# A change to a kernel

A Trainium2 kernel in raw Bass. Each change is traced through the code before it is run; then its result is given, and at the end why.

## The inputs

From the reference program:

~~~python
D_MODEL = 1024
BATCH = 1
SEQ = 256
DEPTH = 1
DEC_BATCH = 8
DEC_SEQ = 1
PAST_LEN = 2048
PAGE_SIZE = 128
N_HEADS = 16
QK_NOPE = 64
QK_ROPE = 32
QK_DIM = QK_NOPE + QK_ROPE
V_HEAD = 64
Q_LORA = 384
KV_LORA = 256
ROPE_THETA = 10000.0
CONV_CH = 1024
CONV_WIDTH = 31
CONV_BUF = CONV_WIDTH - 1
D_FF = 2816
N_BRANCH = 2
N_MOD = 9
Q_BLOCK = 128
EPS = 1e-6
IN_COLS = Q_LORA + KV_LORA + QK_ROPE + 2 * CONV_CH + N_BRANCH * D_MODEL
kernel_name = 'hybrid_mla_conformer_conv_macaron_step'
~~~

The reference program's inputs, by name, type and shape:

~~~text
x_prompt: float32 [1, 256, 1024]
x_sample: float32 [8, 1, 1024]
c_prompt: float32 [1, 1024]
c_sample: float32 [8, 1024]
cache_kv_latent: float32 [160, 128, 256]
cache_k_rope: float32 [160, 128, 32]
state_conv: float32 [8, 30, 1024]
page_table: int32 [8, 16]
w_ada: float32 [1024, 9216]
b_ada: float32 [9216]
g_norm_ffn1: float32 [1024]
w_ffn1_in: float32 [1024, 5632]
w_ffn1_out: float32 [2816, 1024]
g_norm_mix: float32 [1024]
w_in: float32 [1024, 4768]
g_q_lat: float32 [384]
w_uq: float32 [384, 16, 96]
g_q_head: float32 [96]
g_kv_lat: float32 [256]
w_uk: float32 [256, 16, 64]
w_uv: float32 [256, 16, 64]
g_k_head: float32 [96]
w_attn_out: float32 [16, 64, 1024]
w_dw: float32 [31, 1024]
b_dw: float32 [1024]
g_conv_norm: float32 [1024]
b_conv_norm: float32 [1024]
w_conv_out: float32 [1024, 1024]
w_out: float32 [1024, 1024]
g_norm_ffn2: float32 [1024]
w_ffn2_in: float32 [1024, 5632]
w_ffn2_out: float32 [2816, 1024]
~~~

## The kernel

This version passes the check below. Parts that the changes do not touch are left out, as marked.

~~~python
from contextlib import ExitStack
import numpy as np
import concourse.bass as bass
from concourse import mybir
F32 = mybir.dt.float32
F32R = mybir.dt.float32r
I32 = mybir.dt.int32
ALU = mybir.AluOpType
ACT = mybir.ActivationFunctionType
AX_X = mybir.AxisListType.X
ds = bass.ds
P = 128
D = 1024
KT = D // P
SEQ = 256
NB = 8
T = SEQ + NB
NT = 3
TILES = [(0, 128), (128, 128), (256, NB)]
H = 16
NOPE, ROPE, VH = 64, 32, 64
QK = NOPE + ROPE
QL, KL = 384, 256
LAT = QL + KL + ROPE
LT = (QL + KL) // P
FF = 2816
# ... lines 27 to 37 left out
SLOT = 1024
Q_FFN1_IN, Q_FFN1_OUT, Q_QKV, Q_UQV, Q_GATE, Q_AO, Q_CO, Q_WO, Q_FFN2_IN, Q_FFN2_OUT, Q_END = (
    0, 11, 17, 21, 25, 29, 31, 33, 35, 46, 52)
Q_GLU = (19, 20, 23, 24)
GLU_BANKS = ((4, 6), (4, 6), (0, 2), (2, 6))
LAT_BANK = 0
UQ_BANKS = ((2, 3, 4), (5, 6, 7), (0, 1, 2))
# ... lines 45 to 51 left out
ADA_BANK = [6, 2] * 5 + [6, 7, 6, 7, 6, 7, 3, 7]
# ... lines 53 to 55 left out
SF1, CF1, GF1, SM, CM, GM, SF2, CF2, GF2 = range(NMOD)
V_ADA, V_G1, V_GM, V_G2, V_BDW, V_GCN, V_BCN, V_GQH, V_GKH, V_N = 0, 72, 80, 88, 96, 104, 112, 120, 121, 122
# ... lines 58 to 63 stand in the diff
TAPS_FIRST = (2, 3, 3, 0, 2, 3, 0, 3, 3, 0, 3, 3, 0, 2, 2, 2)
GATE_PAGES = (3, 6, 9, 12)
# ... lines 66 to 87 left out
        self.eng, self.sem, self.n, self.i, self.step = eng, sem, 0, None, 0
    def done(self, ins):
        ins.then_inc(self.sem, 1)
        self.n += 1
    def value(self):
        return self.n if self.i is None else self.i * self.step + self.n
    def wait(self):
        self.eng.wait_ge(self.sem, self.value())
    def loop(self, i, step):
        self.i, self.step, self.at = i, step, self.n
# ... lines 98 to 100 left out
def decoder_layer(nc, x, out):
    ctx = ExitStack()
    with ctx:
        def sem(name):
            return ctx.enter_context(nc.semaphore(name))
        base = [1152]
        def sb(name, shape, dt=F32, at=None):
            size = 4 * int(np.prod(shape[1:]))
            size = (size + 31) // 32 * 32
            if at is None:
                at = base[0]
                base[0] += size
            assert at + size <= 229344, (name, at, size)
            return nc.alloc_sbuf_tensor_at(name, shape, dt, offset=at)
        ring = base[0]
        raw = sb("raw", [P, 4, SLOT])
        wH = sb("wH", [P, 4, SLOT], F32R)
        wL = sb("wL", [P, 4, SLOT], F32R)
# ... lines 119 to 124 left out
        epsc = sb("epsc", [P, 1])
        vecT = sb("vecT", [P, V_N])
        gbc = sb("gbc", [P, B_N])
# ... lines 128 to 137 left out
        ident = const[:, C_ID:C_ID + P]
        sel = const[:, C_SEL:C_SEL + H]
        W = base[0]
        X = W + 25088 + 17088
# ... lines 142 to 148 left out
        wukF = sb("wukF", [P, 2, D], at=X + 41152)
# ... lines 150 to 171 left out
        o = X
        lat = sb("lat", [P, NT, LAT], at=o)
# ... lines 174 to 180 stand in the diff
        krT = sb("krT", [P, 2, P], at=o + 12544)
        nsum = sb("nsum", [P, 2, NPG, H], at=o + 13568)
        krq = sb("krq", [P, NPG, ROPE], at=o + 15616)
        ssr = sb("ssr", [P, 2, NPG], at=o + 17664)
# ... lines 185 to 192 stand in the diff
        o += 32768
# ... lines 194 to 199 stand in the diff
        kTH = sb("kTH", [P, 2, KL], F32R, at=o)
        kTL = sb("kTL", [P, 2, KL], F32R, at=o + 2048)
# ... lines 202 to 216 left out
        kvTn = sb("kvTn", [P, 2, NB], at=o); o += 64
        krTn = sb("krTn", [ROPE, NB], at=o); o += 32
        qnT = sb("qnT", [P, H // 2, NB], at=o); o += 256
        qrT = sb("qrT", [P, H, NB], at=o); o += 512
        olat = sb("olat", [P, 2, H, NB], at=o); o += 1024 + 160
        krope = sb("krope", [P, NT, ROPE], at=o); o += 384
        ss6 = sb("ss6", [P, 6], at=o); o += 32
        ri6 = sb("ri6", [P, 6], at=o); o += 32
# ... lines 225 to 231 stand in the diff
        mx = sb("mx", [P, 2, H], at=o); o += 128
        rl = sb("rl", [P, 2, H], at=o)
# ... lines 234 to 238 left out
        junk = u[:, :, :].rearrange("p a b -> p (a b)")
# ... lines 240 to 242 left out
        SCORES = [(0, 0), (2, 320)]
        PS = ctx.enter_context(nc.psum_tensor("PS", [P, 8, 512], F32))
# ... lines 245 to 258 left out
        w_in = [sem(f"w_in{k}") for k in range(4)]
        w_hi, w_lo, w_used = sem("w_hi"), sem("w_lo"), sem("w_used")
        g_free = sem("g_free")
        sq_sum = sem("sq_sum")
        sq_done, ssq_ps, root_done, un_done, uh_done, u_ready = map(
# ... lines 264 to 269 stand in the diff
            ["lat", "k0", "k1", "k2", "wuk", "kt0", "kt1", "samples", "qabs",
             "qt0", "snew", "qt1", "zst"])}
        BY_ACT = {n: i + 1 for i, n in enumerate(
            ["k0", "k1", "k2", "v", "uq0", "uq1", "uq2", "wuk", "kt0", "kt1", "qabs", "qt0", "qt1"])}
        BY_DVE = {n: i + 1 for i, n in enumerate(["lat"])}
        def filled(eng, n):
            eng.wait_ge(use_ps, FILLED[n])
        def read(eng, n):
            eng.wait_ge(*((use_act, BY_ACT[n]) if n in BY_ACT else (use_dve, BY_DVE[n])))
        latH_done, latL_done, zst_done = sem("latH_done"), sem("latL_done"), sem("zst_done")
        new_sb = sem("new_sb")
        ss6_set, tok_ready, tok_sq, tok_ss, tok_root, tok_done = map(
            sem, ["ss6_set", "tok_ready", "tok_sq", "tok_ss", "tok_root", "tok_done"])
# ... lines 283 to 304 left out
        block = ctx.enter_context(nc.Block())
        def wview(w):
# ... lines 307 to 315 stand in the diff
                             ).then_inc(w_in[k], 16)
            def put(dst, src):
                sp.dma_start(dst, src).then_inc(written, 16)
# ... lines 319 to 360 left out
            def ffn_in(q0, w, first=False):
                v = wview(w)
                def quad(j, first=False, between=()):
                    for k in range(4):
                        col = (k // 2) * FF + 256 * j
# ... lines 366 to 379 left out
            def ffn_out(q0, w, between=()):
                v = wview(w)
                for n in range(24):
                    k0, k1 = OUT_KTS[n % 6]
                    col = 256 * (n // 6)
# ... lines 385 to 388 left out
            def pair_stage(q0, v, col0, pairs):
                with sp.Fori(0, pairs // 2) as i:
                    for n in range(4):
                        col = col0 + 512 * i + 256 * (n // 2)
                        chunk(q0 + i, n, v[:, 4 * (n % 2):4 * (n % 2) + 4, ds(col, 256)], 4, 256)
            ffn_in(Q_FFN1_IN, x["w_ffn1_in"], first=True)
            ffn_out(Q_FFN1_OUT, x["w_ffn1_out"],
                    [(i, c, min(n + c, 23)) for i, n in ((7, 7), (8, 10), (9, 14), (10, 16), (11, 20), (12, 23)) for c in range(4)])
# ... lines 397 to 417 stand in the diff
                if t < 2:
                    put(out["kv_latent_prompt"][0, t0:t0 + n, :], kv)
                    put(out["k_rope_prompt"][0, t0:t0 + n, :], kr)
                else:
# ... lines 422 to 428 stand in the diff
            def gate_quad(i):
                for n in range(4):
                    col = gate_col + 512 * i + 256 * (n // 2)
                    chunk(Q_GATE + i, n, win[:, 4 * (n % 2):4 * (n % 2) + 4, ds(col, 256)], 4, 256)
            sp.wait_ge(w_lo, 4 * Q_GATE)
            ada_load(ADA_FFN)
            sp.wait_ge(w_used, 4 * Q_GATE)
# ... lines 436 to 460 left out
            sp.wait_ge(w_used, 4 * Q_CO)
            ada_load(ADA_ATTN + 1)
            wo = wview(x["w_out"])
            for i in range(2):
                for n in range(4):
                    col = 512 * i + 256 * (n % 2)
# ... lines 467 to 469 left out
            for half in range(2):
                c = slice(512 * half, 512 * half + 512)
                for t, (t0, n) in ((0, TILES[0]), (2, TILES[2])) if half else enumerate(TILES):
                    sp.wait_ge(fin_sb, NT * half + min(t, NT - 1 - half) + 1)
# ... lines 474 to 481 left out
        def _(pool):
            nc.gpsimd.memset(vrow[:, :], 0.0).then_inc(memz, 1)
            nc.gpsimd.memset(ones[:, :], 1.0).then_inc(memz, 1)
            nc.gpsimd.memset(epsc[:, :], EPS).then_inc(memz, 1)
            nc.gpsimd.memset(zbuf[:, :, 0:CW - 1], 0.0).then_inc(memz, 1)
            def early_sum(n):
                for kt in range(1, SUMMED[n] + 1):
                    pool.wait_ge(sq_done, KT * n + kt + 1)
                    nc.gpsimd.tensor_tensor(u[:, 0, :], u[:, 0, :], u[:, kt, :], ALU.add).then_inc(sq_sum, 1)
                    pool.wait_ge(sq_sum, sum(SUMMED[:n]) + kt)
            early_sum(0)
# ... lines 493 to 498 stand in the diff
            own = Own(pool, own_pool)
            g = nc.gpsimd
# ... lines 501 to 512 left out
            def conv_sum(f_):
# ... lines 514 to 516 left out
                else:
                    pool.wait_ge(ysum_done, f_)
                    g.tensor_tensor(ysum[:, :], ysum[:, :], u[:, f_, :], ALU.add).then_inc(ysum_done, 1)
            pool.wait_ge(st_sb, 4)
            sample_rows(0)
            for b in range(NB):
# ... lines 523 to 526 left out
                nc.gpsimd.tensor_tensor(krq[:, :, :], kr, kr, ALU.mult).then_inc(kr_sq, 1)
# ... lines 528 to 536 left out
            for kt in range(1, KT):
                pool.wait_ge(ysq_done, kt + 1)
                g.tensor_tensor(mrg[:, 0, :], mrg[:, 0, :], mrg[:, kt, :], ALU.add).then_inc(ysq_sum, 1)
# ... lines 540 to 542 left out
        def _(act):
            own = Own(act, own_act)
            f = nc.scalar.activation
            def ahead(q, k, width=SLOT):
                act.wait_ge(w_used, 4 * q + k + 1)
                hi(q + 1, k, width)
            def hi(q, k, width):
                act.wait_ge(w_in[k], 16 * q + 16)
                f(wH[:, k, 0:width], raw[:, k, 0:width], ACT.Copy).then_inc(w_hi, 1)
            act.wait_ge(memz, 1)
            for name, at in (("g_q_lat", B_GQL), ("g_kv_lat", B_GKL), ("g_q_head", B_GQH), ("g_k_head", B_GKH)):
                z = x[name].rearrange("(r n) -> r n", r=1)
                act.dma_start(grow[0:1, at:at + z.shape[1]], z).then_inc(in_gain, 16)
            for name, r in (("b_ada", V_ADA), ("g_norm_ffn1", V_G1), ("g_norm_mix", V_GM), ("g_norm_ffn2", V_G2),
                            ("b_dw", V_BDW), ("g_conv_norm", V_GCN), ("b_conv_norm", V_BCN)):
                z = x[name].rearrange("(r n) -> r n", n=P)
                act.dma_start(vrow[r:r + z.shape[0], :], z).then_inc(in_vec, 16)
            for name, r in (("g_q_head", V_GQH), ("g_k_head", V_GKH)):
                act.dma_start(vrow[r:r + 1, 0:QK], x[name].rearrange("(r n) -> r n", r=1)).then_inc(in_vec, 16)
# ... lines 562 to 566 left out
            def squares(n, kts=range(KT)):
                for kt in kts:
                    f(u[:, kt, :], h[:, kt, :], ACT.Square).then_inc(sq_done, 1)
            def root(n, bank):
                act.wait_ge(ssq_ps, n + 1)
                f(rs[:, :], PS[:, bank, 0:T], ACT.Sqrt, bias=epsc[:, :], scale=1.0 / D).then_inc(root_done, 1)
            def shifted(n):
                act.wait_ge(un_done, 9 * n + 1)
                f(uH[:, :, SEQ:T], u[:, :, SEQ:T], ACT.Copy).then_inc(uh_done, 1)
                shift = (SF1, SM, SF2)[n]
                for kt in range(KT):
                    act.wait_ge(un_done, 9 * n + kt + 2)
                    f(uH[:, kt, 0:SEQ], u[:, kt, 0:SEQ], ACT.Identity,
                      bias=mod[:, KT * shift + kt, 0:1]).then_inc(uh_done, 1)
# ... lines 581 to 585 left out
            f(wdw[:, :, :].rearrange("p a b -> p (a b)"), PS[:, 7, 200:200 + KT * CW], ACT.Copy).then_inc(vec_sb, 1)
# ... lines 587 to 624 left out
            root(1, 2)
            shifted(1)
# ... lines 627 to 638 stand in the diff
            def gate(j):
                for m in range(2):
                    act.wait_ge(prod_done, FT + 2 * j + m + 1)
                    f(gsg[:, m, :], PS[:, GLU_BANKS[j][1] + m, 0:T], ACT.Sigmoid).then_inc(sg_done, 1)
            def latent_hi():
                filled(act, "lat")
                f(latH[:, 3:5, 0:SEQ], PS[:, LAT_BANK, :].rearrange("p (a n) -> p a n", a=2), ACT.Copy).then_inc(latH_done, 1)
                f(latH[:, 0:2, 0:SEQ], PS[:, LAT_BANK + 1, :].rearrange("p (a n) -> p a n", a=2), ACT.Copy).then_inc(latH_done, 1)
                f(latH[:, 2, 0:SEQ], PS[:, LAT_BANK + 2, 0:SEQ], ACT.Copy)
                f(latH[:, :, SEQ:T], PS[:, LAT_BANK + 2, SEQ:SEQ + LT * NB].rearrange("p (a n) -> p a n", a=LT), ACT.Copy
                  ).then_inc(latH_done, 1)
# ... lines 650 to 676 stand in the diff
                  ACT.Copy, scale=scale).then_inc(use_act, 1)
            ahead(Q_GLU[0], 0)
            ahead(Q_GLU[0], 1)
# ... lines 680 to 683 left out
            act.wait_ge(in_wuk, 16)
            f(wukH, wukF[:, :, :], ACT.Copy).then_inc(wukh_done, 1)
# ... lines 686 to 700 stand in the diff
                i_ = f(vtok[:, :, 512 * n:512 * n + 512], PS[:, V_BANKS[n]:V_BANKS[n] + 2, :], ACT.Copy)
# ... lines 702 to 709 stand in the diff
            ahead(Q_UQV + 1, 1)
            query_rows(1)
            ahead(Q_UQV + 1, 2)
            query_rows(2)
            ahead(Q_UQV + 1, 3)
            filled(act, "wuk")
            f(wukT[:, :, :].rearrange("p a b -> p (a b)"), PS[:, 4:8, :].rearrange("p a b -> p (a b)"),
# ... lines 717 to 723 stand in the diff
            ahead(Q_GLU[2], 1)
            gate(2)
            head_root(NT + 1, P)
# ... lines 727 to 730 left out
            act.wait_ge(w_used, 4 * Q_GLU[3] + 2)
# ... lines 732 to 736 left out
            i_.then_inc(use_act, 1)
            act.wait_ge(use_act, BY_ACT["qabs"])
            f(qaH[:, :, :, :], qabs[:, :, :, :], ACT.Copy).then_inc(qah_done, 1)
# ... lines 740 to 746 left out
            def state_columns(i):
                act.wait_ge(st_ps, i + 1)
                for n in range(2):
                    f(stbuf[:, 4 * n:4 * n + 4, 4 * i:4 * i + 4, :].rearrange("p f b t -> p f (b t)"),
                      PS[:, 6 + n, 0:480].rearrange("p (f c) -> p f c", f=4), ACT.Copy).then_inc(st_sb, 1)
            def turned(hd):
# ... lines 753 to 755 left out
                f(pTs[:, hd % 2, :], PS[:, 2 + hd % 2, 0:384], ACT.Copy).then_inc(pT_sb, 1)
# ... lines 757 to 769 left out
            def page_hi(pg, n):
# ... lines 771 to 774 left out
                f(kTH[:, n % 2, :], PS[:, 0, 0:KL], ACT.Copy).then_inc(kTH_done, 1)
            def page_sq(pg, n, s, b):
# ... lines 777 to 780 left out
                bank, c = SCORES[s]
# ... lines 782 to 787 left out
            def norm_roots(b, s):
                act.wait_ge(norm_sum, b + 1)
                f(nsum[:, s, :, :], nsum[:, s, :, :], ACT.Sqrt, bias=epsc[:, :], scale=1.0 / QK).then_inc(norm_root, 1)
# ... lines 791 to 850 left out
            for kt in range(KT):
                act.wait_ge(yn_done, kt + 1)
                f(u[:, kt, :], u[:, kt, :], ACT.Silu, scale=vecT[:, V_GCN + kt:V_GCN + kt + 1],
                  bias=vecT[:, V_BCN + kt:V_BCN + kt + 1]).then_inc(ysilu_done, 1)
# ... lines 855 to 892 left out
        def _(dve):
# ... lines 894 to 907 left out
            def scales(n):
                part, g = ((CF1, V_G1), (CM, V_GM), (CF2, V_G2))[n]
# ... lines 910 to 943 left out
            def mod_columns(i):
# ... lines 945 to 951 left out
                dve.sem_inc(mod_done, 1)
# ... lines 953 to 993 left out
            def residual(m, b, gate, g):
# ... lines 995 to 1004 left out
                v.tensor_tensor(hs, hs, tmp8[:, :, :], ALU.add).then_inc(g_free, 1)
            def ffn_out(q0, g0, gate, last):
                for n in range(24):
                    if n % 6 == 5:
                        dve.wait_ge(w_used, 4 * q0 + n + 1)
# ... lines 1010 to 1019 left out
            dve.sem_inc(ah_done, 2)
# ... lines 1021 to 1029 left out
            prenorm(1)
            mod_columns(12)
            v.memset(ss6[:, :], 1.0).then_inc(ss6_set, 1)
# ... lines 1033 to 1038 stand in the diff
            def rotate(dst, src, t, n, heads):
                half = ROPE // 2
                cos = const[0:n, C_ROPE + 64 * t:C_ROPE + 64 * t + 32]
                sin = const[0:n, C_ROPE + 64 * t + 32:C_ROPE + 64 * t + 64]
                a, b_ = ropet[0:n, 0, 0:heads, :], ropet[0:n, 1, 0:heads, :]
                def bc(z):
                    return z.unsqueeze(1).to_broadcast([n, heads, z.shape[1]])
                own.done(v.tensor_tensor(a, src, bc(cos), ALU.mult))
                own.done(v.tensor_tensor(b_[:, :, 0:half], src[:, :, half:ROPE], bc(sin[:, 0:half]), ALU.mult))
                own.done(v.tensor_tensor(b_[:, :, half:ROPE], src[:, :, 0:half], bc(sin[:, half:ROPE]), ALU.mult))
                own.wait()
                return v.tensor_tensor(dst, a, b_, ALU.add)
            for i, t in enumerate((2, 0, 1)):
# ... lines 1052 to 1064 stand in the diff
            own.done(v.tensor_copy(kvn[0:NB, :], lat[0:NB, 2, QL:QL + KL]))
            def gated(j):
                dve.wait_ge(w_used, 4 * Q_GLU[j] + 4)
                for m in range(2):
                    dve.wait_ge(sg_done, FT + 2 * j + m + 1)
                    i_ = v.tensor_tensor(zbuf[:, 2 * j + m, CW - 1:CW - 1 + T], gsg[:, m, :],
                                         PS[:, GLU_BANKS[j][0] + m, 0:T], ALU.mult)
                    i_.then_inc(prod_done, 1)
                dve.wait_ge(prod_done, FT + 2 * j + 4)
# ... lines 1074 to 1110 stand in the diff
                filled(dve, "samples")
                own.done(v.tensor_copy(qnT[:, :, :], PS[:, 4, 0:64].rearrange("p (a b) -> p a b", b=NB)))
                own.done(v.tensor_copy(qrT[:, :, :], PS[:, 4, 64:192].rearrange("p (a b) -> p a b", b=NB)))
                own.wait()
                dve.sem_inc(rest_sb, 1)
                dve.wait_ge(memz, 5)
                for j in range(4):
                    a = slice(32 * j, 32 * j + 32)
                    own.done(v.tensor_copy(qbd[a, :, j, :].rearrange("p b h -> p h b"), qrT[a, :, :]))
                own.wait()
                dve.sem_inc(rest_sb, 1)
# ... lines 1122 to 1125 left out
            v.tensor_tensor(latL[:, 3:5, 0:SEQ], PS[:, LAT_BANK, :].rearrange("p (a n) -> p a n", a=2),
                            latH[:, 3:5, 0:SEQ].bitcast(F32), ALU.subtract).then_inc(latL_done, 1)
            dve.wait_ge(latH_done, 2)
            v.tensor_tensor(latL[:, 0:2, 0:SEQ], PS[:, LAT_BANK + 1, :].rearrange("p (a n) -> p a n", a=2),
                            latH[:, 0:2, 0:SEQ].bitcast(F32), ALU.subtract).then_inc(latL_done, 1)
            dve.wait_ge(latH_done, 3)
            v.tensor_tensor(latL[:, 2, 0:SEQ], PS[:, LAT_BANK + 2, 0:SEQ], latH[:, 2, 0:SEQ].bitcast(F32), ALU.subtract
                            ).then_inc(latL_done, 1)
            v.tensor_tensor(latL[:, :, SEQ:T], PS[:, LAT_BANK + 2, SEQ:SEQ + LT * NB].rearrange("p (a n) -> p a n", a=LT),
# ... lines 1135 to 1140 stand in the diff
            dve.sem_inc(use_dve, 1)
# ... lines 1142 to 1148 stand in the diff
            for k in range(4):
                ahead(Q_GLU[1], k, SLOT if k < 2 else 768)
# ... lines 1151 to 1155 left out
            head_norm(0, ktok[0][:, :, :], P).then_inc(tok_done, 1)
# ... lines 1157 to 1159 left out
            head_norm(1, ktok[1][:, :, :], P).then_inc(tok_done, 1)
# ... lines 1161 to 1176 left out
            head_norm(NT + 1, qtok[:, 0, :, :], P).then_inc(tok_done, 1)
            head_sum(NT + 2, P)
            ahead(Q_GLU[2], 2)
            head_norm(NT + 2, qtok[:, 1, :, :], P).then_inc(tok_done, 1)
# ... lines 1181 to 1191 left out
            dve.sem_inc(rest_sb, 1)
# ... lines 1193 to 1195 left out
            def mask_max(hd):
# ... lines 1197 to 1204 left out
                v.tensor_reduce(nm[:, s, 1:2], sS[:, s, 128:384], AX_X, ALU.max, negate=True).then_inc(nmax, 1)
            def heads_out(g):
# ... lines 1207 to 1213 left out
                v.tensor_tensor(otok[:, :, hs, :], PS[:, 4 + g % 2, :].rearrange("p (t h d) -> p t h d", t=2, h=4),
                                rl[:, :, hs].unsqueeze(3).to_broadcast([P, 2, 4, VH]), ALU.mult).then_inc(o_sb, 1)
# ... lines 1216 to 1225 left out
            def page_sum(pg, n, s):
                dve.wait_ge(knsq_done, pg + 3)
                v.tensor_reduce(nsum[:, s, n, :], sqb[:, n % 2, :].rearrange("p (h d) -> p h d", h=H),
                                AX_X, ALU.add).then_inc(knsum_done, 1)
# ... lines 1230 to 1442 left out
        def _(pe):
            mm = nc.tensor.matmul
            tr = nc.tensor.transpose
            def product(dst, a, b, start, stop):
                mm(dst, a[0], b[0], start=start, stop=False)
                mm(dst, a[0], b[1], start=False, stop=False)
                return mm(dst, a[1], b[0], start=False, stop=stop)
# ... lines 1450 to 1472 left out
            for kt in range(KT):
# ... lines 1474 to 1476 left out
                bank = (0, 1, 4, 5)[kt % 4]
# ... lines 1478 to 1487 left out
            def mod_rows(i):
                slot, use = ADA_SLOT[i], ADA_SLOT[:i].count(ADA_SLOT[i]) + 1
                bank = ADA_BANK[i]
                if bank in ADA_BANK[:i]:
                    pe.wait_ge(mod_turned, max(k for k in range(i) if ADA_BANK[k] == bank) + 1)
# ... lines 1493 to 1507 left out
            mm(PS[:, 5, 0:B_N - 512], ones[0:1, :], grow[0:1, 512:B_N], start=True, stop=True).then_inc(gain_ps, 1)
# ... lines 1509 to 1557 left out
            def pairs(q0, g0, mov, lo_, hi_):
                with pe.Fori(lo_, hi_) as j:
                    for m in range(2):
                        pe.wait_ge(g_free, g0 + 2 * j + m + 1)
# ... lines 1562 to 1577 stand in the diff
            def lat_t(dst, t, c0, w):
                n = TILES[t][1]
# ... lines 1580 to 1586 stand in the diff
                for t in range(2):
                    lat_t(PS[:, LAT_BANK, SEQ * i + P * t:SEQ * i + P * t + P], t, QL + P * i, P)
# ... lines 1589 to 1602 left out
            for t, (t0, n) in enumerate(TILES):
                if t == 0:
# ... lines 1605 to 1611 stand in the diff
                                     (wukH[:, kt, 512 * c:512 * c + 512], wukL[:, kt, 512 * c:512 * c + 512]),
                                     kt == 0, kt == 1)
                i_.then_inc(use_ps, 1)
            for n_ in range(2):
                pe.wait_ge(w_lo, 4 * Q_UQV + n_ + 1)
# ... lines 1617 to 1624 left out
                i_.then_inc(w_used, 1)
            for n_ in range(6):
                q, k = Q_UQV + (n_ + 2) // 4, (n_ + 2) % 4
# ... lines 1628 to 1640 stand in the diff
                    at = KL * j + 128 * kt
                    i_ = tr(PS[:, 4 + at // 512, at % 512:at % 512 + 128], wukF[:, kt, 128 * j:128 * j + 128], ident)
# ... lines 1643 to 1647 left out
            for t, before in ((0, "uq2"), (1, "wuk")):
                read(pe, before)
                pe.wait_ge(tok_done, t + 1)
                by_head(4 * t, ktok[t])
            read(pe, "kt0")
            glu(2, 0)
            glu(2, 1)
# ... lines 1655 to 1664 stand in the diff
            glu(3, 1)
            read(pe, "wuk")
# ... lines 1667 to 1694 left out
            def scores(hd):
# ... lines 1696 to 1699 left out
                mm(PS[:, b, 128:384], qT[:, hd, 128:256], kT[:, hd, :], start=True, stop=True).then_inc(sc_ps, 1)
# ... lines 1701 to 1719 left out
            def values(hd):
# ... lines 1721 to 1729 left out
                mm(PS[:, b, c], pTs[:, hd % 2, 256:384], vtok[:, 1, vc], start=False, stop=True).then_inc(pv_ps, 1)
            def denominator(b, s):
                pe.wait_ge(lsum_done, b + 1)
                mm(PS[:, 0, 448:448 + H], ones[:, :], lsum[:, s, :], start=True, stop=True).then_inc(den_ps, 1)
# ... lines 1734 to 1911 left out
~~~

## The check

Each version is built for the chip and then run in the instruction-level simulator with its race detector on. The run must end, and the outputs must be finite and agree with the reference within bounds. A version can fail by a data race, a semaphore race, a deadlock, NaN or inf, wrong values, a read of memory that it has not written, or a refusal by the build. The simulator fills memory that was never written with NaN and refuses most reads of bytes that still belong to an earlier tile. The race detector takes semaphore waits and drains, with what follows from them, as order. Queue order serves between TensorE's matmuls and transposes, except in the row-tile case below; on another engine it does not order a compute instruction's write after an earlier compute instruction's read, whatever the distance. It also counts as data races, when nothing orders them, two engines on one PSUM bank and 32-partition quadrant, reads included; two matmuls from different row tiles of one tiling mode into one bank and quadrant; and two Pool instructions in which different Q7 cores both read or both write the same 16 partitions, the cores being counted from each operand's start partition. A wait on an engine's compute instruction covers its earlier compute instructions. Most reads of SBUF or PSUM bytes last written under another tensor's name are refused, padding included.

## Change 1, to the kernel above

~~~diff
--- before.py
+++ after.py
@@ -58,6 +58,8 @@
 B_GQL, B_GKL, B_GQH, B_GKH, B_N = 0, 384, 640, 736, 832
 C_ID, C_MASK, C_ROPE, C_NEW, C_SEL, C_N = 0, 128, 512, 704, 832, 848
 QUAD = 32
+STRIPS = [slice(QUAD * g, QUAD * g + NB) for g in range(4)]
+LATQ = LAT // 4
 SUMMED = (4, 5, 3)
 FIN_BANKS = ((2, 3), (6, 7), (0, 1))
 TAPS = (0, 1, 1, 0, 2, 2, 1, 3, 2, 4, 2, 4, 2, 4, 1, 2)
@@ -174,7 +176,8 @@
         latH = sb("latH", [P, LT, T], F32R, at=o + 8064)
         latL = sb("latL", [P, LT, T], F32R, at=o + 8064 + 5280)
         ropet = sb("ropet", [P, 2, H, ROPE], at=o + 8064)
-        qnrow = sb("qnrow", [NB, H, NOPE], at=o + 12160)
+        qnrow = sb("qnrow", [P, H // 4, NOPE], at=o + 12160)
+        qr4 = sb("qr4", [P, H // 4, 4, ROPE], at=o + 13184)
         otok = sb("otok", [P, 2, H, VH], at=o)
         mrg = sb("mrg", [P, KT, T], at=o + 8448)
         kr2 = sb("kr2", [P, 2, NPG, ROPE], at=o + 8448)
@@ -185,8 +188,10 @@
         o += 18624
         qT = sb("qT", [QK, H, SEQ], at=o)
         kT = sb("kT", [QK, H, SEQ], at=o + 16384)
-        ktok = [sb(f"ktok{t}", [P, H, QK], at=a) for t, a in enumerate([o, o + 6144, o + 16384])]
-        qr4 = sb("qr4", [NB, H, 4, ROPE], at=o)
+        ktok = [sb(f"ktok{t}", [P, H, QK], at=a) for t, a in enumerate([o, o + 6144])]
+        ktokS = sb("ktokS", [P, H // 4, QK], at=o + 16384)
+        lqTn = sb("lqTn", [P, 3, NB], at=o + 16384 + 1568)
+        hssS = sb("hssS", [P, H // 4], at=o + 16384 + 1536)
         kv2 = sb("kv2", [P, 2 * NPG, KL], at=o)
         sig = sb("sig", [P, 2 * KT, T], at=o)
         fin = sb("fin", [P, NT, D], at=W)
@@ -194,6 +199,7 @@
         qtok = sb("qtok", [P, NT, H, QK], at=o)
         sS = sb("sS", [P, 2, 384], at=o + 8192)
         pS = sb("pS", [P, 2, 384], at=o + 11264)
+        qtokS = qtok[:, 2, 0:H // 4, :]
         pTs = sb("pTs", [P, 2, 384], at=o + 14336)
         zst = sb("zst", [CW - 1 + NB, D], at=X + 14208)
         ctmp = sb("ctmp", [P, 2, T], at=o)
@@ -225,7 +231,7 @@
         hss = sb("hss", [P, 6, H], at=o); o += 384
         hrs = sb("hrs", [P, 6, H], at=o); o += 384
         gqk = sb("gqk", [P, 1], at=o); o += 32
-        gqkb = sb("gqkb", [NB, QK], at=o); o += 384
+        gqkb = sb("gqkb", [P, QK], at=o); o += 384
         nm = sb("nm", [P, 2, 2], at=o); o += 32
         o += 64
         ls = sb("ls", [P, 2, H], at=o)
@@ -264,6 +270,8 @@
             sem, ["sq_done", "ssq_ps", "root_done", "un_done", "uh_done", "u_ready"])
         sg_done, prod_done, ah_done = sem("sg_done"), sem("prod_done"), sem("ah_done")
         lat_sq, lat_root, lat_ready = sem("lat_sq"), sem("lat_root"), sem("lat_ready")
+        lat_rows = sem("lat_rows")
+        uq_in = [sem(f"uq_in{k}") for k in range(4)]
         use_ps = sem("use_ps")
         use_act, use_dve = sem("use_act"), sem("use_dve")
         FILLED = {n: i + 1 for i, n in enumerate(
@@ -307,9 +315,11 @@
             return w.rearrange("(k p) n -> p k n", p=P)
         @block.sync
         def _(sp):
-            def chunk(q, k, src, n_k, width, first=False):
+            def chunk(q, k, src, n_k, width, first=False, used=False):
                 if first:
                     sp.wait_ge(ada_used, 1)
+                elif used:
+                    sp.wait_ge(w_used, 4 * q + k - 3)
                 else:
                     sp.wait_ge(w_lo, 4 * q + k - 3)
                 sp.dma_start(raw[:, k, 0:n_k * width].rearrange("p (k n) -> p k n", k=n_k), src
@@ -397,21 +407,29 @@
             win = wview(x["w_in"])
             for i in range(2):
                 for k in range(4):
-                    chunk(Q_QKV + i, k, win[:, 4 * i + k:4 * i + k + 1, 0:LAT], 1, LAT)
+                    chunk(Q_QKV + i, k, win[:, 4 * i + k:4 * i + k + 1, 0:LAT], 1, LAT, used=i > 0)
             sp.wait_ge(w_used, 4 * Q_QKV)
             sp.dma_start(wukF[:, :, :], x["w_uk"].rearrange("(k p) h d -> p k (h d)", p=P)).then_inc(in_wuk, 16)
             def glu_quad(j):
                 for k in range(4):
                     col = LAT + (1 - k // 2) * D + 256 * j
-                    chunk(Q_GLU[j], k, win[:, 4 * (k % 2):4 * (k % 2) + 4, col:col + 256], 4, 256)
-            uq = x["w_uq"].rearrange("(k p) h d -> p k (h d)", p=P)
+                    chunk(Q_GLU[j], k, win[:, 4 * (k % 2):4 * (k % 2) + 4, col:col + 256], 4, 256, used=j in (0, 2))
+            uq = x["w_uq"].rearrange("(k p) (g h) d -> p k g (h d)", p=P, g=4)
+            def query_chunk(n):
+                k = (n + 2) % 4
+                q = Q_UQV + (n + 2) // 4
+                sp.wait_ge(w_used, 4 * q + k - 3)
+                for m in range(2):
+                    sp.dma_start(raw[:, k, 0:768].rearrange("p (k g c) -> p k g c", k=3, g=2)[:, :, m, :],
+                                 uq[:, :, 2 * (n % 2) + m, P * (n // 2):P * (n // 2) + P]
+                                 ).then_inc(w_in[k] if m else uq_in[k], 16)
             uv = x["w_uv"].rearrange("(k p) h d -> p k (h d)", p=P)
             glu_quad(0)
             glu_quad(1)
             for n in range(2):
                 chunk(Q_UQV, n, uv[:, :, 512 * n:512 * n + 512], 2, 512)
             for n in range(2):
-                chunk(Q_UQV, 2 + n, uq[:, :, 256 * n:256 * n + 256], 3, 256)
+                query_chunk(n)
             sp.wait_ge(lat_ready, NT)
             for t, (t0, n) in enumerate(TILES):
                 kv, kr = lat[0:n, t, QL:QL + KL], krope[0:n, t, :]
@@ -422,7 +440,7 @@
                     put(out["kv_latent_sample"].rearrange("b o n -> (b o) n"), kv)
                     put(out["k_rope_sample"].rearrange("b o n -> (b o) n"), kr)
             for n in range(2, 6):
-                chunk(Q_UQV + 1, n - 2, uq[:, :, 256 * n:256 * n + 256], 3, 256)
+                query_chunk(n)
             glu_quad(2)
             glu_quad(3)
             gate_col = LAT + 2 * D
@@ -493,6 +511,7 @@
             early_sum(1)
             pool.wait_ge(ada_used, ADA_FFN)
             nc.gpsimd.memset(kvn[:, :], 0.0)
+            nc.gpsimd.memset(ktokS[:, :, NOPE:QK], 0.0)
             nc.gpsimd.memset(qbd[:, :, :, :], 0.0).then_inc(memz, 1)
             pool.wait_ge(pv_ps, H)
             nc.gpsimd.memset(S[:, :, NPG, :], NEG).then_inc(memz, 1)
@@ -627,12 +646,15 @@
             for q, k in [(Q_QKV + i // 4, i % 4) for i in range(8)]:
                 ahead(q, k, LAT if q == Q_QKV else SLOT)
             act.wait_ge(ss6_set, 1)
-            for t in (2, 0, 1):
+            for t in (0, 1, 2):
                 n = TILES[t][1]
                 own.wait()
-                f(junk[0:n, 0:QL], PS[0:n, 2 * t, 0:QL], ACT.Square, scale=QL ** -0.5,
-                  accum_out=ss6[0:n, 2 * t:2 * t + 1])
-                own.done(f(junk[0:n, 512:512 + KL], PS[0:n, 2 * t + 1, 0:KL], ACT.Square, scale=KL ** -0.5,
+                zq, zk = PS[0:n, 2 * t, 0:QL], PS[0:n, 2 * t + 1, 0:KL]
+                if t == 2:
+                    act.wait_ge(lat_rows, 4)
+                    zq, zk = lat[0:n, t, 0:QL], lat[0:n, t, QL:QL + KL]
+                f(junk[0:n, 0:QL], zq, ACT.Square, scale=QL ** -0.5, accum_out=ss6[0:n, 2 * t:2 * t + 1])
+                own.done(f(junk[0:n, 512:512 + KL], zk, ACT.Square, scale=KL ** -0.5,
                            accum_out=ss6[0:n, 2 * t + 1:2 * t + 2]))
             own.wait()
             f(ss6[:, :], ss6[:, :], ACT.Sqrt, bias=epsc[:, :]).then_inc(lat_root, 1)
@@ -650,27 +672,36 @@
             def key_rows(t):
                 n = TILES[t][1]
                 filled(act, f"k{t}")
+                if t == 2:
+                    f(ktokS[:, :, 0:NOPE], PS[:, 4, 0:256].rearrange("p (h d) -> p h d", d=NOPE), ACT.Copy
+                      ).then_inc(use_act, 1)
+                    return
                 f(ktok[t][0:n, :, 0:NOPE], PS[0:n, 2 * t:2 * t + 2, :].rearrange("p a (h d) -> p (a h) d", d=NOPE),
                   ACT.Copy).then_inc(use_act, 1)
             def query_rows(p):
                 act.wait_ge(w_used, 4 * Q_UQV + 2 * p + 4)
-                for t in range(NT):
-                    m = TILES[t][1]
-                    i_ = f(qtok[0:m, t, :, :].rearrange("p h d -> p (h d)")[:, 512 * p:512 * p + 512],
-                           PS[0:m, UQ_BANKS[p][t], :], ACT.Copy)
-                i_.then_inc(use_act, 1)
+                for t in range(2):
+                    f(qtok[:, t, :, :].rearrange("p (g h) d -> p g (h d)", g=4)[:, :, P * p:P * p + P],
+                      PS[:, UQ_BANKS[p][t], :].rearrange("p (g c) -> p g c", g=4), ACT.Copy)
+                f(qtokS.rearrange("p h d -> p (h d)")[:, P * p:P * p + P], PS[:, UQ_BANKS[p][2], 0:P], ACT.Copy
+                  ).then_inc(use_act, 1)
             def head_sq(i, tok, n):
                 act.wait_ge(tok_sq, i + 1)
-                f(junk[0:n, 0:H * QK], tok, ACT.Square).then_inc(tok_ss, 1)
+                f(junk[:, 0:n * QK], tok.rearrange("p h d -> p (h d)"), ACT.Square).then_inc(tok_ss, 1)
             def head_root(i, n):
+                z = hss[0:n, i, 0:H // 4 if i == NT else H]
                 act.wait_ge(tok_root, 2 * i + 1)
-                f(hss[0:n, i, :], hss[0:n, i, :], ACT.Sqrt, bias=epsc[0:n, :], scale=1.0 / QK).then_inc(tok_root, 1)
+                f(z, z, ACT.Sqrt, bias=epsc[0:n, :], scale=1.0 / QK).then_inc(tok_root, 1)
             def key_sq(t):
-                head_sq(t, ktok[t][0:TILES[t][1], :, :], TILES[t][1])
+                if t == 2:
+                    head_sq(t, ktokS[:, :, :], H // 4)
+                else:
+                    head_sq(t, ktok[t][:, :, :], H)
             def query_sq(i):
-                t = (2, 0, 1)[i]
-                n = TILES[t][1]
-                head_sq(NT + i, qtok[0:n, t, :, :].rearrange("p h d -> p (h d)"), n)
+                if i == 0:
+                    head_sq(NT, qtokS, H // 4)
+                else:
+                    head_sq(NT + i, qtok[:, i - 1, :, :], H)
             def by_head(name, dst, t, b, scale=1.0):
                 filled(act, name)
                 f(dst[:, :, 128 * t:128 * t + 128], PS[0:QK, b:b + 4, :].rearrange("p a (h n) -> p (a h) n", n=128),
@@ -686,15 +717,19 @@
             ahead(Q_GLU[1], 0)
             ahead(Q_GLU[1], 1)
             gate(1)
+            act.wait_ge(uq_in[2], 16)
             ahead(Q_GLU[1], 2, 768)
+            act.wait_ge(uq_in[3], 16)
             ahead(Q_GLU[1], 3, 768)
             key_rows(0)
             key_sq(0)
             key_rows(1)
             head_root(0, P)
             key_rows(2)
+            act.wait_ge(uq_in[0], 16)
             ahead(Q_UQV, 0, 768)
             key_sq(1)
+            act.wait_ge(uq_in[1], 16)
             ahead(Q_UQV, 1, 768)
             act.wait_ge(w_used, 4 * Q_UQV + 2)
             for n in range(2):
@@ -702,8 +737,10 @@
             i_.then_inc(use_act, 1)
             head_root(1, P)
             key_sq(2)
+            act.wait_ge(uq_in[2], 32)
             ahead(Q_UQV, 2, 768)
             head_root(2, NB)
+            act.wait_ge(uq_in[3], 32)
             ahead(Q_UQV, 3, 768)
             query_rows(0)
             ahead(Q_UQV + 1, 0)
@@ -717,7 +754,7 @@
               ACT.Copy).then_inc(use_act, 1)
             query_sq(0)
             by_head("kt0", kT, 0, 0)
-            head_root(NT, NB)
+            head_root(NT, P)
             query_sq(1)
             by_head("kt1", kT, 1, 4)
             ahead(Q_GLU[2], 0)
@@ -1033,6 +1070,9 @@
             for i in range(8):
                 q, k = Q_QKV + i // 4, i % 4
                 ahead(q, k, LAT if q == Q_QKV else SLOT)
+            dve.wait_ge(w_used, 4 * Q_QKV + 8)
+            for g, a in enumerate(STRIPS):
+                v.tensor_copy(lat[0:NB, 2, LATQ * g:LATQ * g + LATQ], PS[a, 4, 0:LATQ]).then_inc(lat_rows, 1)
             dve.wait_ge(lat_root, 1)
             own.done(v.reciprocal(ri6[:, :], ss6[:, :]))
             own.wait()
@@ -1052,13 +1092,17 @@
                 n = TILES[t][1]
                 if i >= 1:
                     dve.wait_ge(lat_ready, i)
-                v.scalar_tensor_tensor(out=lat[0:n, t, 0:QL], in0=PS[0:n, 2 * t, 0:QL],
+                zq, zk, zr = PS[0:n, 2 * t, 0:QL], PS[0:n, 2 * t + 1, 0:KL], PS[0:n, 2 * t + 1, KL:KL + ROPE]
+                if t == 2:
+                    dve.wait_ge(lat_rows, 4)
+                    zq, zk, zr = lat[0:n, t, 0:QL], lat[0:n, t, QL:QL + KL], lat[0:n, t, QL + KL:LAT]
+                v.scalar_tensor_tensor(out=lat[0:n, t, 0:QL], in0=zq,
                                        scalar=ri6[0:n, 2 * t:2 * t + 1], in1=gbc[0:n, B_GQL:B_GQL + QL],
                                        op0=ALU.mult, op1=ALU.mult)
-                v.scalar_tensor_tensor(out=lat[0:n, t, QL:QL + KL], in0=PS[0:n, 2 * t + 1, 0:KL],
+                v.scalar_tensor_tensor(out=lat[0:n, t, QL:QL + KL], in0=zk,
                                        scalar=ri6[0:n, 2 * t + 1:2 * t + 2], in1=gbc[0:n, B_GKL:B_GKL + KL],
                                        op0=ALU.mult, op1=ALU.mult)
-                rotate(krope[0:n, t:t + 1, :], PS[0:n, 2 * t + 1, KL:KL + ROPE].unsqueeze(1), t, n, 1
+                rotate(krope[0:n, t:t + 1, :], zr.unsqueeze(1), t, n, 1
                        ).then_inc(lat_ready, 1)
             dve.wait_ge(lat_ready, NT)
             dve.wait_ge(memz, 5)
@@ -1074,37 +1118,54 @@
                 dve.sem_inc(g_free, 1)
             def head_sum(i, n):
                 dve.wait_ge(tok_ss, i + 1)
+                if i in (2, NT):
+                    z = hssS[:, :] if i == 2 else hss[:, i, 0:H // 4]
+                    own.done(v.tensor_reduce(z, junk[:, 0:H // 4 * QK].rearrange("p (h d) -> p h d", h=H // 4),
+                                             AX_X, ALU.add))
+                    own.wait()
+                    if i == 2:
+                        for g, a in enumerate(STRIPS):
+                            own.done(v.tensor_copy(hss[0:NB, i, 4 * g:4 * g + 4], hssS[a, :]))
+                        own.wait()
+                    dve.sem_inc(tok_root, 1)
+                    return
                 v.tensor_reduce(hss[0:n, i, :], junk[0:n, 0:H * QK].rearrange("p (h d) -> p h d", h=H),
                                 AX_X, ALU.add).then_inc(tok_root, 1)
             def head_inverse(i, n):
                 dve.wait_ge(tok_root, 2 * i + 2)
-                own.done(v.reciprocal(hrs[0:n, i, :], hss[0:n, i, :]))
+                m = H // 4 if i == NT else H
+                own.done(v.reciprocal(hrs[0:n, i, 0:m], hss[0:n, i, 0:m]))
                 own.wait()
             def head_norm(i, tok3, n):
                 head_inverse(i, n)
-                return v.tensor_tensor(tok3, tok3, hrs[0:n, i, :].unsqueeze(2).to_broadcast([n, H, QK]), ALU.mult)
+                m = H // 4 if i == NT else H
+                return v.tensor_tensor(tok3, tok3, hrs[0:n, i, 0:m].unsqueeze(2).to_broadcast([n, m, QK]), ALU.mult)
             def key_rope(t):
                 n = TILES[t][1]
                 read(dve, f"k{t}")
+                if t == 2:
+                    for a in STRIPS:
+                        own.done(v.tensor_copy(ktokS[a, :, NOPE:QK],
+                                               krope[0:NB, 2, :].unsqueeze(1).to_broadcast([NB, H // 4, ROPE])))
+                    own.wait()
+                    dve.sem_inc(tok_sq, 1)
+                    return
                 own.done(v.tensor_copy(ktok[t][0:n, :, NOPE:QK], krope[0:n, t, :].unsqueeze(1).to_broadcast([n, H, ROPE])))
                 own.wait()
                 dve.sem_inc(tok_sq, 1)
             def query_rope(t):
-                n = TILES[t][1]
-                part = qtok[0:n, t, :, NOPE:QK]
-                own.done(rotate(part, part, t, n, H))
+                part = qtokS[:, :, NOPE:QK] if t == 2 else qtok[:, t, :, NOPE:QK]
+                own.done(rotate(part, part, t, P, H // 4 if t == 2 else H))
                 own.wait()
                 dve.sem_inc(tok_sq, 1)
             def samples_norm():
-                q_ = qtok[0:NB, 2, :, :]
-                own.done(head_norm(NT, q_, NB))
-                own.wait()
-                own.done(v.tensor_tensor(q_, q_, gqkb[:, :].unsqueeze(1).to_broadcast([NB, H, QK]), ALU.mult))
-                own.wait()
-                own.done(v.tensor_copy(qnrow[:, :, :], qtok[0:NB, 2, :, 0:NOPE]))
-                filled(dve, "kt1")
+                own.done(head_norm(NT, qtokS, P))
+                own.wait()
+                own.done(v.tensor_tensor(qtokS, qtokS, gqkb[:, :].unsqueeze(1).to_broadcast([P, H // 4, QK]), ALU.mult))
+                own.wait()
+                own.done(v.tensor_copy(qnrow[:, :, :], qtokS[:, :, 0:NOPE]))
                 for r in range(4):
-                    own.done(v.tensor_copy(qr4[:, :, r, :], qtok[0:NB, 2, :, NOPE:QK]))
+                    own.done(v.tensor_copy(qr4[:, :, r, :], qtokS[:, :, NOPE:QK]))
                 own.wait()
                 dve.sem_inc(tok_done, 1)
             def samples_q():
@@ -1135,6 +1196,8 @@
                             latH[:, :, SEQ:T].bitcast(F32), ALU.subtract).then_inc(latL_done, 1)
             own.done(v.tensor_copy(kvTn[:, :, :], PS[:, LAT_BANK + 2, SEQ + 3 * NB:SEQ + 5 * NB].rearrange(
                 "p (a n) -> p a n", a=2)))
+            own.done(v.tensor_copy(lqTn[:, :, :], PS[:, LAT_BANK + 2, SEQ:SEQ + 3 * NB].rearrange(
+                "p (a n) -> p a n", a=3)))
             own.done(v.tensor_copy(krTn[:, :], PS[0:ROPE, LAT_BANK + 2, SEQ + 5 * NB:SEQ + 6 * NB]))
             dve.wait_ge(latL_done, 4)
             own.wait()
@@ -1142,7 +1205,7 @@
             dve.wait_ge(wukh_done, 1)
             v.tensor_tensor(wukL, wukF[:, :, :], wukH.bitcast(F32), ALU.subtract).then_inc(wukl_done, 1)
             own.done(v.tensor_tensor(gqk[:, :], vecT[:, V_GQH:V_GQH + 1], vecT[:, V_GKH:V_GKH + 1], ALU.mult))
-            own.done(v.tensor_tensor(gqkb[:, :], gbc[0:NB, B_GQH:B_GQH + QK], gbc[0:NB, B_GKH:B_GKH + QK], ALU.mult))
+            own.done(v.tensor_tensor(gqkb[:, :], gbc[:, B_GQH:B_GQH + QK], gbc[:, B_GKH:B_GKH + QK], ALU.mult))
             own.wait()
             own.done(v.tensor_scalar(gqkb[:, :], gqkb[:, :], SCALE, None, ALU.mult))
             v.tensor_scalar(gqk[:, :], gqk[:, :], SCALE, None, ALU.mult).then_inc(rest_sb, 1)
@@ -1562,16 +1625,22 @@
                         pair(q0 + j, [(0, 2 * m), (0, 2 * m + 1)], [(0, 4), (4, 8)], 4 * ((g0 + m) % 2), mov, KT)
             ffn_in(Q_FFN1_IN, G_FFN1_IN, 0)
             ffn_out(Q_FFN1_OUT, G_FFN1_OUT, 1)
+            def strips(dst, a, parts, start, stop):
+                for g in range(4):
+                    i_ = mm(dst[STRIPS[g], :], a, parts[g], start=start, stop=stop)
+                return i_
             for kt in range(KT):
                 q, k = Q_QKV + kt // 4, kt % 4
                 pe.wait_ge(w_lo, 4 * q + k + 1)
                 pe.wait_ge(u_ready, KT + 1 + kt + 2)
-                for t, (t0, n) in enumerate(TILES):
+                for t, (t0, n) in enumerate(TILES[0:2]):
                     a = (uH[:, kt, t0:t0 + n], uL[:, kt, t0:t0 + n])
                     product(PS[0:n, 2 * t, 0:QL], a, (wH[:, k, 0:QL], wL[:, k, 0:QL]), kt == 0, kt == KT - 1)
-                    i_ = product(PS[0:n, 2 * t + 1, 0:LAT - QL], a, (wH[:, k, QL:LAT], wL[:, k, QL:LAT]),
-                                 kt == 0, kt == KT - 1)
-                i_.then_inc(w_used, 1)
+                    product(PS[0:n, 2 * t + 1, 0:LAT - QL], a, (wH[:, k, QL:LAT], wL[:, k, QL:LAT]),
+                            kt == 0, kt == KT - 1)
+                strips(PS[:, 4, 0:LATQ], u[:, kt, SEQ:T],
+                       [raw[:, k, LATQ * g:LATQ * g + LATQ] for g in range(4)], kt == 0, kt == KT - 1
+                       ).then_inc(w_used, 1)
             def glu(j, part):
                 za, zb = GLU_BANKS[j]
                 pair(Q_GLU[j], [(0, 2 * part), (0, 2 * part + 1)], [(0, 4), (4, 8)], zb if part == 0 else za, (uH, uL), KT)
@@ -1580,7 +1649,7 @@
                 return tr(dst, lat[0:n, t, c0:c0 + w], ident[0:n, 0:n])
             pe.wait_ge(mod_turned, ADA_FFN)
             glu(0, 0)
-            pe.wait_ge(lat_ready, 1)
+            pe.wait_ge(lat_rows, 4)
             glu(0, 1)
             pe.wait_ge(lat_ready, NT)
             for i in range(2):
@@ -1605,7 +1674,10 @@
                     read(pe, "lat")
                 if t == 2:
                     pe.wait_ge(g_free, G_GLU + 4)
-                for c in range(2):
+                    for kt in range(2):
+                        i_ = strips(PS[:, 4, 0:256], kvTn[:, kt, :],
+                                    [wukF[:, kt, 256 * g:256 * g + 256] for g in range(4)], kt == 0, kt == 1)
+                for c in range(2 if t < 2 else 0):
                     for kt in range(2):
                         i_ = product(PS[0:n, 2 * t + c, :],
                                      (latH[:, 3 + kt, t0:t0 + n], latL[:, 3 + kt, t0:t0 + n]),
@@ -1628,13 +1700,18 @@
                 if n_ % 2 == 0:
                     read(pe, ("k2", "v", "uq0")[n_ // 2])
                 pe.wait_ge(w_lo, 4 * q + k + 1)
-                for t, (t0, n) in enumerate(TILES):
+                for t, (t0, n) in enumerate(TILES[0:2]):
                     bank, c0 = UQ_BANKS[n_ // 2][t], 256 * (n_ % 2)
                     for kt in range(3):
-                        i_ = product(PS[0:n, bank, c0:c0 + 256], (latH[:, kt, t0:t0 + n], latL[:, kt, t0:t0 + n]),
-                                     (wH[:, k, 256 * kt:256 * kt + 256], wL[:, k, 256 * kt:256 * kt + 256]),
-                                     kt == 0, kt == 2)
-                i_.then_inc(w_used, 1)
+                        product(PS[0:n, bank, c0:c0 + 256], (latH[:, kt, t0:t0 + n], latL[:, kt, t0:t0 + n]),
+                                (wH[:, k, 256 * kt:256 * kt + 256], wL[:, k, 256 * kt:256 * kt + 256]),
+                                kt == 0, kt == 2)
+                for kt in range(3 if n_ % 2 else 0):
+                    i_ = strips(PS[:, UQ_BANKS[n_ // 2][2], 0:P], lqTn[:, kt, :],
+                                [raw[:, k - 1 + m, 256 * kt + P * e:256 * kt + P * e + P]
+                                 for m in range(2) for e in range(2)], kt == 0, kt == 2)
+                if n_ % 2:
+                    i_.then_inc(w_used, 2)
             read(pe, "uq1")
             for j in range(H // 2):
                 for kt in range(2):
@@ -1655,10 +1732,13 @@
             read(pe, "kt1")
             pe.wait_ge(tok_done, 3)
             for j in range(H // 2):
-                tr(PS[:, 4, NB * j:NB * j + NB], qnrow[:, 2 * j:2 * j + 2, :].rearrange("p a d -> p (a d)"), ident[0:NB, 0:NB])
+                a = STRIPS[j // 2]
+                tr(PS[:, 4, NB * j:NB * j + NB],
+                   qnrow[a, 2 * (j % 2):2 * (j % 2) + 2, :].rearrange("p a d -> p (a d)"), ident[a, a])
             for hd in range(H):
+                a = STRIPS[hd // 4]
                 i_ = tr(PS[:, 4, 64 + NB * hd:64 + NB * hd + NB],
-                        qr4[:, hd, :, :].rearrange("p r d -> p (r d)"), ident[0:NB, 0:NB])
+                        qr4[a, hd % 4, :, :].rearrange("p r d -> p (r d)"), ident[a, a])
             i_.then_inc(use_ps, 1)
             glu(3, 0)
             pe.wait_ge(sg_done, FT + 6)
~~~

### Trace

1. Hunks in order.
- `STRIPS` = partitions 0:8, 32:40, 64:72, 96:104. `LATQ` = 672/4 = 168.
- `qnrow` becomes [128,4,64]; `qr4` becomes [128,4,4,32] at X+13184.
- New `ktokS`, `hssS`, `lqTn` in the `kT` area; view `qtokS`; `gqkb` gets 128 partitions.
- New semaphores `lat_rows`, `uq_in[0..3]`.
- SP: `chunk(used=)` waits on `w_used`; `query_chunk` issues two DMAs per slot.
- Pool: memset of `ktokS[:, :, NOPE:QK]`.
- ACT: latent squares reordered; sample keys and queries copied from 128 PSUM partitions; `uq_in` waits.
- DVE: four strip copies from bank 4 into `lat`; strip versions of sum, norm, rope; `filled(dve, "kt1")` removed; `lqTn` copy.
- PE: `strips` matmuls reading `raw`, `u`, `wukF`; `w_used` by 2; `lat_rows` wait; transposes into bank 4 from `qnrow[a]`, `qr4[a]`, `ident[a, a]`.

2. Space. `qnrow` takes 1024 bytes, X+12160..13184. `qr4` takes 2048, ending X+15232, inside `latH`/`latL` (X+8064..18624), above `ropet` (ends X+12160). `ktokS` takes 1536 bytes, `hssS` 32 at +1536, `lqTn` 96 at +1568. These three are disjoint. `gqkb` stays at 384 bytes.

3. PE now reads `raw`. Can SP overwrite a slot too early? Q_QKV=17. Chunk (18,0) waits `w_used` ≥ 72−3 = 69, and PE's kt=0 step brings it from 68 to 69 on the last strip matmul. Chunk (18,3) waits 72, reached at kt=3. `glu_quad(0)` (q=19) waits 73..76, which are kt=4..7. PE reads `raw` after `w_lo` ≥ 4q+k+1, which follows ACT's `w_in[k]` wait through lines partly left out. `used=` closes the overwrite.

4. Query slots. n=0,1 are (21,2),(21,3) and wait 83, 84. n=2..5 are (22,0..3) and wait 85..88.
PE values: the V chunks give 85, 86; n_=1 gives 88, n_=3 gives 90, n_=5 gives 92. The total of six matches the old code.
n_=1 reads slots 2,3 of q=21. Their overwrite by n=4,5 waits 87, 88, both met only by the jump to 88.
`glu_quad(2)` (q=23) waits 89..92, met at 90 and 92, after n_=3 and n_=5.
Deadlock? ACT `ahead(21,2)` needs 87, so n_=1, which needs `w_lo` 88 and `read k2`; `key_rows(2)` and `ahead(20,3)` come earlier on ACT. n_=3 needs `w_lo` 90, from `ahead(21,0)` and `ahead(21,1)` with `w_used` 85, 86. No cycle appears.
`uq_in[2]`: 16 at n=0, 32 at n=4, with 87 between them. `w_in[k]` still rises by 16 per quad.

5. Latent strips. The output is `PS[strip g, 4, 0:168]`, with both operands starting at partition 0 and K=128. That is one row tile, four column tiles, four quadrants. Each `start=True` clears only its own quadrant, as the Trainium skill's page "PSUM — Partial Sum Buffer" states for the zero region.
DVE reads after `w_used` ≥ 76. ACT reads `lat` after `lat_rows` ≥ 4. DVE rewrites `lat` in place after `lat_root`, which follows ACT's `own.wait()`.
`glu(0,0)` writes banks 6,7. `glu(0,1)` writes 4,5 after `pe.wait_ge(lat_rows, 4)`. That wait frees bank 4.

6. Sample keys. The strips write only 8 partitions of each quadrant, yet `key_rows(2)` reads `PS[:, 4, 0:256]` whole. The other partitions hold `glu(1,1)` products, columns 0:264, under the same tensor `PS`: written and finite. The strips follow `g_free` ≥ G_GLU+4.
Outside the strips the rope columns of `ktokS` come from the Pool memset. It is covered by the next instruction's `memz` increment, the fifth, and DVE waits `memz` ≥ 5 before `key_rope`. Whether older tenants of those bytes are finished by `ada_used` rests on lines left out.

7. Sample queries. The banks are 4, 7, 2, columns 0:128, all written earlier on 128 partitions (GLU, keys). Strip g = 2m+e takes columns 128p.. of group g, matching `uq[:, :, 2*(n%2)+m, ...]`.
`query_rope(2)` now rotates 128 partitions with `const[0:128, C_ROPE+128:...]`. The values on partitions 32 and up come from host code that is left out.

8. The removed `filled(dve, "kt1")` guarded the old `qr4`, which overlapped `ktok`. The new `qr4` overlaps `latH`/`latL`, whose last PE readers are the n_=5 products. The chain is `w_used` 92, `query_rows(2)`, `query_sq(0)`, `tok_ss`, `head_sum`, `head_root`, `samples_norm`. The writes therefore come after those reads. `kT` overwrites `lqTn` and `ktokS` after `filled "kt0"`, later than n_=5 on PE and later than `key_sq(2)` on ACT.

9. Final transposes. Do they come from different row tiles into one bank and quadrant? The Trainium skill's page "TensorE: Matmul & The Clock Gate" states that a transpose is a matmul, and that the row position follows the partition where the operands start in SBUF.
- j=0,1: operands on 0:8, row 0, output `PS[:, 4, 0:16]`.
- j=2,3: operands on 32:40, row 32, columns 16:32.
- j=4,5: row 64. j=6,7: row 96, columns 48:64.
- hd=0..3: row 0 again, columns 64:96. hd=12..15: row 96, columns 160:192.

Every transpose has K=8 and 128 output partitions, so all share one tiling mode and write all four quadrants of bank 4. The only waits, `read(pe, "kt1")` and `pe.wait_ge(tok_done, 3)`, stand before the loops. The only increment is on the last `tr`. Nothing separates j=1 from j=2.
The page "PSUM — Partial Sum Buffer" states that different row tiles may not access one bank at once and that software must synchronise them. The check withdraws queue order across row tiles, and disjoint columns do not help. Before the change every operand started at partition 0. The pair j=1, j=2 is an unordered bank conflict on every schedule.

10. Legality. `ident[a, a]` is an 8×8 identity block on the same partitions as the data. The starts 0/32/64/96 are the allowed tile positions. The strip matmuls use plain F32 operands, and the cross-quadrant DVE copies have one input each. No printed line breaks a stated operand rule.

11. Weighing. The ring counts, bank hand-overs and partly written reads close on printed waits. The rope constants could give wrong values, but that would show only at the end of the run. The row-tile conflict in bank 4 is certain and comes earlier. A refusal at build or a fault in unseen lines could precede it, but nothing printed shows one. The run is expected to stop on a data race at the `qnrow` transposes.

Verdict before the run: it fails with a data race (chance of passing: 14 in 100).

### Result

The version failed with a data race.

~~~text
PsumBankConflict: PSUM bank conflict (core 0): PE WRITE(PS) and the earlier PE WRITE(PS) both use PSUM bank 4, partitions 0-31, and nothing orders them: the earlier instruction is PE instruction #2732 and engine PE is only synchronized with PE instructions through #2634. PSUM collision: two Tensor Engine matmuls from different row tiles (stationary operands at SBUF partitions 0 and 32, tiling mode 32x128) write the same PSUM bank quadrant (partitions 0-127 and 0-127) without ordering. The PE array runs different row tiles of one tiling mode concurrently; on trn2 this is NRT error 1004 (PSUM_COLLISION) at 4 or more fp32 columns per matmul and silently wrong sums at 1-2 columns.
Prior Instruction I-9720 :  PE Matmult out=[dt.float32@PS_set+2056:[[4096, 128], [1, 8]]] in=[dt.float32@const_56_set:[[848, 8], [1, 8]], dt.float32@qnrow_105_set+128:[[256, 8], [1, 128]]] start_tensor_calc=True stop_tensor_calc=True is_transpose=True tile_size=(32, 128) tile_position=(0, 0) 
Current Instruction I-9721 :  PE Matmult out=[dt.float32@PS_set+2064:[[4096, 128], [1, 8]]] in=[dt.float32@const_56_set+27168:[[848, 8], [1, 8]], dt.float32@qnrow_105_set+8192:[[256, 8], [1, 128]]] start_tensor_calc=True stop_tensor_calc=True is_transpose=True tile_size=(32, 128) tile_position=(32, 0) 
~~~

## Trying a fix

Step 9 names this fault: I-9720 is the j=1 transpose from `qnrow` at partition 0, I-9721 the j=2 one at partition 32, both into bank 4. The `qr4` loop repeats the slip. A repair must order each row tile's last transpose before the next tile's first.

~~~diff
--- before.py
+++ after.py
@@ -271,5 +271,5 @@
         sg_done, prod_done, ah_done = sem("sg_done"), sem("prod_done"), sem("ah_done")
         lat_sq, lat_root, lat_ready = sem("lat_sq"), sem("lat_root"), sem("lat_ready")
-        lat_rows = sem("lat_rows")
+        lat_rows, strip_tr = sem("lat_rows"), sem("strip_tr")
         uq_in = [sem(f"uq_in{k}") for k in range(4)]
         use_ps = sem("use_ps")
@@ -1732,13 +1732,14 @@
             read(pe, "kt1")
             pe.wait_ge(tok_done, 3)
-            for j in range(H // 2):
-                a = STRIPS[j // 2]
-                tr(PS[:, 4, NB * j:NB * j + NB],
-                   qnrow[a, 2 * (j % 2):2 * (j % 2) + 2, :].rearrange("p a d -> p (a d)"), ident[a, a])
-            for hd in range(H):
-                a = STRIPS[hd // 4]
-                i_ = tr(PS[:, 4, 64 + NB * hd:64 + NB * hd + NB],
-                        qr4[a, hd % 4, :, :].rearrange("p r d -> p (r d)"), ident[a, a])
-            i_.then_inc(use_ps, 1)
+            for g, a in enumerate(STRIPS):
+                if g > 0:
+                    pe.wait_ge(strip_tr, g)
+                for j in (2 * g, 2 * g + 1):
+                    tr(PS[:, 4, NB * j:NB * j + NB],
+                       qnrow[a, 2 * (j % 2):2 * (j % 2) + 2, :].rearrange("p a d -> p (a d)"), ident[a, a])
+                for hd in range(4 * g, 4 * g + 4):
+                    i_ = tr(PS[:, 4, 64 + NB * hd:64 + NB * hd + NB],
+                            qr4[a, hd % 4, :, :].rearrange("p r d -> p (r d)"), ident[a, a])
+                i_.then_inc(strip_tr if g < 3 else use_ps, 1)
             glu(3, 0)
             pe.wait_ge(sg_done, FT + 6)
~~~

All six transposes of a row tile now run together, and `strip_tr` reaches 1, 2 and 3 before tiles 32, 64 and 96 begin. PE waits only on its own earlier instructions, so no cycle arises; `use_ps` still rises once, and columns are unchanged. One semaphore is added. The remaining risk is a fault that the stop hid, above all the rope constants on partitions 32 and up, which rest on left-out host code. Chance of passing: 74 in 100.

The patched version passed the check.

The pass confirms that three waits on `strip_tr` remove the conflict, and that the outputs agree with the reference; it was not run on a chip. The patch cures the fault. It gives up the overlap of the four row tiles. "A repair must order" is too narrow: separate banks per row tile would also do. No other printed place moves an SBUF operand of a TensorE instruction to partition 32, 64 or 96.

## Why change 1 failed

The rule stands in the Trainium skill's page "PSUM — Partial Sum Buffer": software must synchronise different row tiles of one tiling mode that write one bank and quadrant, disjoint columns included. Before the change `ident[0:NB, 0:NB]` and operands at partition 0 kept every transpose in one row tile, where queue order serves.

A chip would likely be harmed: that page measures error 1004 at 4 or more fp32 columns per matmul, and these write 8.

The trace in hindsight. Step 9 decided it and named the pair that was reported. Steps 3, 6 and 8 rested partly on left-out lines: the `w_lo` chain, the body of `pair`, the tenants before `ada_used`, and DVE's call order up to `samples_norm`. The patched version leaves those places alone and passes, which clears them in the simulator only. The doubt of steps 7 and 11 over the rope constants is settled too: the patched version still rotates 128 partitions with them, and its outputs agree with the reference. The doubt over a refusal at build is also settled, since the kernel built.

To carry over. When a change moves the SBUF start partition of matmul or transpose operands to 32, 64 or 96, list the row tile, bank and quadrants of every TensorE instruction that no wait orders against it, neighbours or not. Different row tiles of one tiling mode writing one bank and quadrant need an order between them, such as a semaphore wait, or separate banks.
